# A change to a kernel

A Trainium2 kernel in raw Bass. Each change is traced through the code before it is run; then its result is given, and at the end why.

## The inputs

From the reference program:

~~~python
D_MODEL = 1024
BATCH = 1
SEQ = 512
DEPTH = 2
N_MIXERS = 2
N_META = 16
N_HEADS = 8
HEAD_DIM = D_MODEL // (2 * N_HEADS)
V_DIM = 2 * HEAD_DIM
CONV_WIDTH = 3
CONV_GROUPS = 8
D_FF = 4 * D_MODEL
Q_BLOCK = 128
RMS_EPS = 1e-6
N_ATTN_LAYERS = (DEPTH + 1) // 2
N_CONV_LAYERS = DEPTH // 2
DEPTH_2 = 1
CHUNK = 64
D_MIX = D_MODEL
D_POOL = D_MIX // 2
POOL_WINDOWS = (2, 4, 8, 16)
N_POOL_GROUPS = len(POOL_WINDOWS)
POOL_GROUP = D_POOL // N_POOL_GROUPS
D_RWKV = D_MIX - D_POOL
RWKV_HEAD = 64
N_RWKV_HEADS = D_RWKV // RWKV_HEAD
DECAY_LORA = 64
AAA_LORA = 64
D_SHIFT = 3 * D_RWKV + DECAY_LORA + AAA_LORA
D_IN = 2 * D_POOL + D_SHIFT + D_RWKV
NORM_EPS = 1e-6
GN_EPS = 64e-5
_drawn_inputs = setup_inputs
def setup_inputs(seed=0):
    out = dict(first_inputs(seed))
    for name, value in second_inputs(seed + 1).items():
        if name != "x":
            out[name + "_2"] = value
    return out
def setup_inputs(seed=0):
    import zlib
    import numpy as np
    out = dict(_drawn_inputs(seed))
    spreads = {}
    factors = {'pool_scale_2': 7.931,
     'a0_2': 6.386,
     'k_k_2': 21.71,
     'k_a_2': 3.415,
     'gn_gain_2': 6.109,
     'gn_bias_2': 28.195}
    for name, (base, spread) in spreads.items():
        noise = np.random.default_rng([zlib.crc32(name.encode()), seed]).standard_normal(out[name].shape)
        drawn = base * np.exp(spread * noise) if base else spread * noise
        out[name] = __import__('jax').numpy.asarray(drawn.astype(out[name].dtype))
    for name, factor in factors.items():
        out[name] = (out[name] * factor).astype(out[name].dtype)
    return out
~~~

## The kernel

This version passes the check below. Parts that the changes do not touch are left out, as marked.

~~~python
from contextlib import ExitStack
import math
import numpy as np
import concourse.bass as bass
from concourse import mybir
F32 = mybir.dt.float32
F32R = mybir.dt.float32r
ACT = mybir.ActivationFunctionType
ALU = mybir.AluOpType
P = 128
D = 1024
KT = D // P
META, SEQ = 16, 512
TOK = META + SEQ
# ... lines 15 to 20 left out
ALL = (0, TOK)
NEED = (META - (CW - 1), TOK)
OUT = (META, TOK)
SPLIT = META + SEQ // 2
BANK = 512
# ... lines 26 to 31 left out
C_IDENT, C_ONES, C_DIST = 0, P, 2 * P
C_BLK = C_DIST + TOK
# ... lines 34 to 37 left out
HD = 64
# ... lines 39 to 50 left out
def where(cols):
    a, b = cols
    off = BANK - SPLIT
    return [(a, SPLIT, a + off, BANK), (SPLIT, b, BANK, b + off)], slice(a + off, b + off)
def part(cols, half=None):
    return where(cols)[0] if half is None else [where(cols)[0][half]]
def block_part(cols, half=None):
    if cols[1] - cols[0] > BANK:
        return part(cols, half)
    mid = BANK + SPLIT - cols[0]
    return [[(*cols, BANK, 2 * BANK)], [(cols[0], SPLIT, BANK, mid)], [(SPLIT, cols[1], mid, 2 * BANK)]][
        0 if half is None else half + 1]
def block_slice(cols):
    p = block_part(cols)
    return slice(p[0][2], p[-1][3])
def tokens(cols, half=None, off=0):
    p = part(cols, half)
    return slice(p[0][0] - off, p[-1][1] - off)
# ... lines 69 to 80 left out
def square_slot(k, half):
    q = k + KT * half
    return q % 2, TOK // 2 * (q // 2 % 2)
def held(cols, j, half):
    w = cols[1] - cols[0]
    first = SPLIT - cols[0]
    if half is None:
        return [(j, 0, 0, w)] if w <= BANK else [(j, 0, 0, first), ((6, 7, 4, 5)[j], 0, first, w)]
    if half == 0:
        return [(j, 0, 0, first)]
    return [(j, first, first, w)] if w <= BANK else [((6, 7, 4, 5)[j], 0, first, w)]
def program(nc, xT, vecs, consts, mats, weights, out):
    NBLK = weights.shape[0]
    with ExitStack() as whole:
        def sb(name, shape, dt=F32, ctx=whole):
            return ctx.enter_context(nc.sbuf_tensor(name, shape, dt))
        def sem(name):
            return whole.enter_context(nc.semaphore(name))
        hres = sb("hres", [P, KT, TOK])
        vec = sb("vec", [P, V_END])
        con = sb("con", [P, C_END])
        raw = sb("raw", [P, 2, D])
        whi = sb("whi", [P, 4, D], F32R)
        wlo = sb("wlo", [P, 4, D], F32R)
        sq = sb("sq", [P, 2, TOK])
        acc = sb("acc", [P, TOK])
        rms = sb("rms", [P, TOK])
        rstd = sb("rstd", [P, 2, TOK])
        t1 = sb("t1", [P, 2, TOK])
        eps_t = sb("eps_t", [P, 2])
        warm = sb("warm", [P, 1])
        mat = sb("mat", [P, 2 * SEQ])
        first = ExitStack()
        xh = sb("xh", [P, KT, TOK], F32R, first)
        xl = sb("xl", [P, KT, TOK], F32R, first)
        NW = NEED[1] - NEED[0]
# ... lines 117 to 123 stand in the diff
            prob = sb("prob", [P, 2, 2, TOK], F32, attn)
# ... lines 125 to 131 stand in the diff
            coef = sb("coef", [P, 40], F32, attn)
# ... lines 133 to 139 stand in the diff
            ah.append(sb("ah1", [P, KT, NW], F32R, mlp))
            al.append(sb("al1", [P, KT, NW], F32R, mlp))
# ... lines 142 to 147 stand in the diff
                return sb(name, [P, *(shape or (NCH, CH))], F32, tri)
            def chain_mats(i):
                return [[mats_of(f"{n}{i}{x}") for x in range(2)] for n in ("MR", "BKt", "UV")]
            DL = [mats_of(f"DL{x}") for x in range(2)]
            Dm, Ya, Yb, Zb = (mats_of(n) for n in ("Dm", "Ya", "Yb", "Zb"))
            PB2, PB4 = (mats_of(n, 2, 2, 4, CH) for n in ("PB2", "PB4"))
            first_mats = chain_mats(0)
            MR, BKt, UV = zip(first_mats, chain_mats(1))
        second = ExitStack()
        x2h = sb("x2h", [P, KT, SEQ], F32R, second)
        x2l = sb("x2l", [P, KT, SEQ], F32R, second)
        sg, av, cs, Gp, Gt, Gi, k2 = (sb(n, [P, SEQ], F32, second) for n in ("sg", "av", "cs", "Gp", "Gt", "Gi", "k2"))
        kn, tw = acc[:, 0:SEQ], con[0:HD, C_DIST:C_DIST + SEQ]
        z = sb("z", [P, 13, 1 + SEQ], F32, second)
        zu = sb("zu", [P, 4, PAD + SEQ], F32, second)
        gate = sb("gate", [P, 8, SEQ], F32, second)
        BK = sb("BK", [P, PAIRS, NCH, 2, CH], F32, second)
        bonus = sb("bonus", [P, PAIRS, SEQ], F32, second)
        g_end = sb("g_end", [P, PAIRS, NCH], F32, second)
        Sg = sb("Sg", [P, CH], F32, second)
        ET, B8 = (b.rearrange("p (c t) -> p c t", t=CH) for b in (k2[:], z[:, 0, 1:]))
        second.close()
        at_ = sq[:, 0, 0:SEQ].rearrange("p (c t) -> p c t", t=CH)
        Wm = rstd[:, 1, 0:SEQ].rearrange("p (c t) -> p c t", t=CH)
        gn_y, gn_sd, gn_c = acc[:, 0:SEQ], rms[:, 0:SEQ], rstd[:, 0, 0:SEQ]
        G = [whole.enter_context(nc.psum_tensor(f"G{i}", [P, 2 * BANK], F32)) for i in range(2)]
        ST = whole.enter_context(nc.psum_tensor("ST", [P, 2 * BANK], F32))
        PO = whole.enter_context(nc.psum_tensor("PO", [P, BANK], F32))
        PV = whole.enter_context(nc.psum_tensor("PV", [P, BANK], F32))
# ... lines 177 to 180 left out
        hi_ready = sem("hi_ready"); lo_ready = sem("lo_ready")
        block_done = sem("block_done"); tile_out = sem("tile_out")
# ... lines 183 to 196 left out
        v_turned = sem("v_turned"); v_copied = sem("v_copied")
# ... lines 198 to 203 left out
        def S(name):
            if name not in sems:
                sems[name] = sem(name)
            return sems[name]
        def bank(n):
            return (G[0][:, 0:BANK], G[0][:, BANK:], G[1][:, 0:BANK], G[1][:, BANK:], ST[:, 0:BANK], ST[:, BANK:],
# ... lines 210 to 214 left out
        HALF = [slice(0, 4), slice(4, 8)]
        ROW = [slice(0, HD), slice(HD, P)]
        B_IN2, B_O2 = 192, 217
        ident = con[:, C_IDENT:C_IDENT + P]
# ... lines 219 to 244 left out
        def queries(i):
            return (0, META) if i == 0 else (META + P * (i - 1), P)
        def span(i):
            return META + P * i
        def score_start(i):
            return BANK - META if span(i) > BANK else BANK
# ... lines 251 to 256 left out
        def qkv_acc(s):
            return G[s % 2 if s < 3 else 0]
# ... lines 259 to 295 left out
        def alpha(p, x, c):
            return z[ROW[x], 1 + p, 1 + CH * c:1 + CH * c + CH]
        def rcv(p, x, c):
            return z[ROW[x], 5 + p, 1 + CH * c:1 + CH * c + CH]
# ... lines 300 to 303 left out
        def _(sp):
# ... lines 305 to 311 left out
            load_rows(1)
            sp.dma_start(con[:, 0:C_BLK], consts[:, 0:C_BLK]).then_inc(con_loaded, 16)
            for k in range(2, 5):
                load_rows(k)
            load_first(1)
            for k in range(5, KT):
                load_rows(k)
            sp.dma_start(con[:, C_BLK:], consts[:, C_BLK:]).then_inc(con2_loaded, 16)
            sp.dma_start(mat[:], mats).then_inc(mat_loaded, 16)
            def load(b, j, s):
                if isinstance(b, int) and b < 2:
                    return
                sp.wait_ge(lo_ready, b - 1)
                src = weights[b] if isinstance(b, int) else weights[bass.ds(b, 1)].rearrange("b p n -> p (b n)")
                sp.dma_start(raw[:, s % 2], src).then_inc(w_loaded[s % 2], 16)
            blocks(sp, 0, NBLK, load)
            for k in range(KT):
                sp.wait_ge(S("out_ready"), k + 1)
                sp.dma_start(out[k * P:(k + 1) * P, :], hres[:, k, META:]).then_inc(stored, 16)
            sp.wait_ge(stored, 16 * KT)
        @block.gpsimd
        def _(pool):
            def low(b, j, s):
                pool.wait_ge(hi_ready, b + 1)
                if not isinstance(b, int) or b >= 4:
# ... lines 337 to 342 stand in the diff
                done = b + HELD
            blocks(pool, done, B_O2 + 3 - done, low)
            pool.wait_ge(tile_out, B_IN2 + 17)
            pool.wait_ge(S("BK_ready"), 4 * PAIRS)
            pool.wait_ge(S("pads_set"), 3)
            pool.wait_ge(con2_loaded, 16)
            n = 0
            for g, w in enumerate(POOL_W):
                src = zu[:, g]
                for i in range(g + 1):
                    dst = t1[:, i % 2]
                    sh = 1 << i
                    if n:
                        pool.wait_ge(S("pool_step"), n)
                    nc.gpsimd.tensor_tensor(dst[:, PAD:], src[:, PAD:], src[:, PAD - sh:PAD + SEQ - sh], ALU.add)\
                        .then_inc(S("pool_step"), 1)
                    src = dst
                    n += 1
                mean = (Gt, Gi, cs, Gp)[g]
                fix = con[:, C_PFIX + 16 * g:C_PFIX + 16 * g + 16]
                pool.wait_ge(S("pool_step"), n)
                nc.gpsimd.tensor_tensor(src[:, PAD:PAD + 16], src[:, PAD:PAD + 16], fix, ALU.mult)\
                    .then_inc(S("pool_step"), 1)
                pool.wait_ge(S("pool_step"), n + 1)
                nc.gpsimd.tensor_scalar(mean[:], src[:, PAD:], 1.0 / w, None, ALU.mult).then_inc(S("pool_step"), 1)
# ... lines 368 to 372 left out
        def _(act):
            def split(b, s):
# ... lines 375 to 381 left out
            def step(b0, n, evac=None):
                def body(b, j, s):
                    if isinstance(b, int):
                        split(b + HELD, s)
# ... lines 386 to 403 left out
            def post_squares(b0, i, cols, layer, n):
                s = 2 * i + 2
                new = b0 + KT
                for j in range(KT - HELD):
                    split(b0 + j + HELD, j)
                    act.wait_ge(tile_out, b0 + j + 1)
# ... lines 410 to 413 left out
                def half_square_of(j, half):
                    c = tokens(cols, half, cols[0])
                    if half:
                        act.wait_ge(tile_out, b0 + j + 1)
# ... lines 418 to 423 left out
                def input_row(k, half):
                    if k < KT:
                        c = tokens(cols, half)
                        act.wait_ge(h_ready, 2 * KT * i + KT * half + k + 1)
                        hi = x2h[:, k, tokens(cols, half, META)] if layer == 2 else xh[:, k, c]
# ... lines 429 to 431 left out
                def input_square(k, half):
# ... lines 433 to 436 left out
                    nc.scalar.activation(t1[:, r, o:o + c.stop - c.start], hres[:, k, c], ACT.Square).then_inc(sq_ready, 1)
# ... lines 438 to 440 left out
                split(new, 0)
# ... lines 442 to 445 left out
                split(new + 1, 1)
# ... lines 447 to 449 left out
                split(new + 2, 2)
# ... lines 451 to 453 left out
                split(new + 3, 3)
# ... lines 455 to 462 left out
            def mlp(layer, cols, i, pre):
                b0 = B_MLP[layer]
                w = cols[1] - cols[0]
                for c in range(FF_CHUNKS + 1):
                    if c < FF_CHUNKS:
                        f = 5 * layer + c + 1
                        def up(b, j, s4):
                            act.wait_ge(tile_out, b + 1)
                            nc.scalar.activation(tile(ah[f % 2], j, slice(0, w)), t1[:, s4 % 2, 0:w], ACT.Square)\
                                .then_inc(a_hi, 1)
                            act.wait_ge(a_ready, j + (8 * f - 1))
                            nc.scalar.activation(act2[:, s4 % 2, 0:w], t1[:, s4 % 2, 0:w], ACT.Square)\
# ... lines 475 to 483 left out
            split(0, 0)
            for k in range(KT):
                act.wait_ge(h_loaded[k], 16)
                if k in (4, 6):
                    split(k // 2 - 1, k // 2 - 1)
# ... lines 489 to 496 left out
            def turned_weights(t):
                i = t % 5
                rows = queries(i)[1]
# ... lines 500 to 505 left out
                nc.scalar.activation(aT[0:META, t % 2, 0, 0:rows], mb[0:META, m0:m0 + rows], ACT.Copy).then_inc(at_copied, 1)
            def attended(t):
                h, i = divmod(t, 5)
                rows = queries(i)[1]
# ... lines 510 to 512 left out
                nc.scalar.activation(o_all[0:rows, h % 2, i, :], PV[0:rows, 0:P], ACT.Copy, scale=rden[0:rows, 0, t:t + 1])\
# ... lines 514 to 517 left out
                nc.scalar.activation(o_sq[0:rows, :], o_all[0:rows, h % 2, i, :], ACT.Square, accum_out=oss[0:rows, t:t + 1])\
                    .then_inc(oss_ready, 1)
            def exponentials(n):
                rows, w = queries(n % 5)[1], span(n % 5)
                for c in range(2):
# ... lines 523 to 525 left out
                    nc.scalar.activation(prob[0:rows, n % 2, c, 0:w], negs[0:rows, n % 2, c, 0:w], ACT.Exp, scale=-1.0,
                                         bias=nmax[0:rows, c, n:n + 1], accum_out=den[0:rows, c, n:n + 1])\
# ... lines 528 to 531 left out
            for s in range(TURNS):
                prev, cur = tiles(s - 1), tiles(s)
                if cur and s % 3 == 0:
                    h = s // 3 - 1
                    act.wait_ge(v_turned, h + 1)
                    if h >= 2:
                        act.wait_ge(o_ready, 5 * (h - 1))
                    nc.scalar.activation(vtok[:, h % 2, 1:5, :], G[1][:, BANK:].rearrange("p (j v) -> p j v", v=P), ACT.Copy)\
                        .then_inc(v_copied, 1)
                    nc.scalar.activation(vtok[0:META, h % 2, 0, :], G[1][0:META, 0:P], ACT.Copy).then_inc(v_copied, 1)
# ... lines 542 to 560 left out
                if s < 24:
                    split(s + 3, (s + 3) % 4)
# ... lines 563 to 567 left out
                if s % 3 == 2 and s < 24:
# ... lines 569 to 572 left out
                    nc.scalar.activation(biasT[:, h % 2], con[:, C_DIST:C_DIST + TOK], ACT.Copy, scale=slope)\
                        .then_inc(bias_ready, 1)
                if prev and prev[-1] % 5 == 4:
                    h = prev[-1] // 5
                    act.wait_ge(oss_ready, 5 * (h + 1))
                    hs = slice(5 * h, 5 * h + 5)
# ... lines 579 to 581 left out
            split(B_AO + 3, 3)
            post_squares(B_AO, 0, NEED, 0, 2)
            mlp(0, NEED, 1, (1, 0))
            for j in range(KT):
                for r in range(3):
                    b = B_CI + 3 * j + r
                    split(b + HELD, b % 4)
# ... lines 589 to 592 left out
            for j in range(25):
                split(B_IN2 + j + HELD, (B_IN2 + j) % 4)
                p, i = feature_step(j)
                if j == 1:
                    act.wait_ge(S("shifted"), 1)
                    nc.scalar.activation(tw[:], z[0:HD, 0, 1:], ACT.Tanh).then_inc(S("tanh_ready"), 1)
# ... lines 599 to 614 left out
                for n in {20: range(4), 21: (4,), 22: (5,), 23: (6,), 24: (7,)}.get(j, ()):
                    act.wait_ge(tile_out, B_IN2 + 18 + n)
# ... lines 617 to 620 left out
            def system(p, name, g):
                n2 = 2 * p + g + 1
                if name == "rv":
                    act.wait_ge(S("rv_turned"), p + 1)
                    for x in range(2):
                        nc.scalar.activation(UV[p % 2][x][ROW[1 - x]], chunks(bank(0))[ROW[1 - x]], ACT.Copy)\
# ... lines 627 to 648 left out
            def tail(p, name, c):
# ... lines 650 to 654 left out
                elif name == "sd":
                    act.wait_ge(S("var_ready"), p + 1)
                    nc.scalar.activation(gn_sd, bank(7), ACT.Sqrt, scale=1.0 / HD, bias=eps_t[:, 1:2])\
# ... lines 658 to 665 left out
            for steps in (STEPS, ENDS):
# ... lines 667 to 669 left out
                for kind, n, name, g in steps:
# ... lines 671 to 674 left out
                    elif kind == out_ and n % KT == KT - 1:
                        b = B_O2 + n // KT + 4
                        split(b, b % 4)
            last_high(KT - 1)
            for j in range(KT):
                act.wait_ge(tile_out, B_O2 + j + 1)
                if j >= 2:
                    act.wait_ge(psq_added, POST_ADD * 4 + j - 1)
                nc.scalar.activation(sq[:, j % 2, 0:SEQ], hres[:, j, META:], ACT.Square).then_inc(psq_ready, 1)
            stat_root(9, OUT)
        @block.vector
        def _(dve):
            def stat_recip(s, cols, half=None):
                c = tokens(cols, half)
                dve.wait_ge(rms_ready, stat_count(s, half))
                nc.vector.reciprocal(rstd[:, s % 2, c], rms[:, c]).then_inc(rstd_ready, 1)
            def low_x(f, layer, n, k, cols, half=None):
# ... lines 692 to 694 left out
                o = tokens(cols, half, META) if layer == 2 else c
# ... lines 696 to 705 left out
            def tile_to_m(j, acc_of, c, pos, before, count):
                mt = tile(m, j, c)
                if before is None:
                    nc.vector.tensor_copy(mt, acc_of[:, pos]).then_inc(count, 1)
                else:
                    dve.wait_ge(tile_out, j + (before + 1))
                    nc.vector.tensor_tensor(mt, acc_of[:, pos], mt, ALU.add).then_inc(count, 1)
            def out_tiles(b0, cols, before):
                def body(b, j, s):
                    dve.wait_ge(block_done, b + 1)
                    tile_to_m(j, G[s % 2], slice(0, cols[1] - cols[0]), block_slice(cols), before, tile_out)
# ... lines 717 to 721 left out
            def last_tiles(i, b0, cols, before, norm, pre):
                s = 2 * i + 1
                new = b0 + KT
                def half_tile(j, half):
# ... lines 726 to 730 left out
                    tile_to_m(j, bank(j - HELD), c, slice(0, c.stop - c.start), before, tile_out if half else half_out)
                def scaled(k, half):
                    o = tokens(cols, half, cols[0])
                    nc.vector.scalar_tensor_tensor(m[:, k, o], m[:, k, o], gain(*norm, k), rstd[:, s % 2, tokens(cols, half)],
# ... lines 735 to 747 left out
                for j in range(KT - HELD):
                    dve.wait_ge(block_done, b0 + j + 1)
                    tile_to_m(j, G[j % 2], slice(0, cols[1] - cols[0]), block_slice(cols), before, tile_out)
# ... lines 751 to 782 left out
            def held_tile(n, b, cols):
                if n < HELD:
                    return [(bank(g)[:, p0:p0 + o1 - o0], slice(o0, o1)) for g, p0, o0, o1 in held(cols, n, None)]
                return [(G[b % 2][:, block_slice(cols)], slice(0, cols[1] - cols[0]))]
            def mlp(layer, cols, s):
                b0 = B_MLP[layer]
                pos = block_slice(cols)
                w = cols[1] - cols[0]
                for c in range(FF_CHUNKS):
                    if c < FF_CHUNKS:
                        f = 5 * layer + c + 1
                        n0 = 32 * layer + 8 * c
                        def low(j, s4):
                            dve.wait_ge(a_hi, j + (8 * f + 1))
                            dve.wait_ge(sqr_ready, j + (n0 + 1))
                            nc.vector.tensor_tensor(tile(al[f % 2], j, slice(0, w)), act2[:, s4 % 2, 0:w],
                                                    tile(ah[f % 2], j, slice(0, w)).bitcast(F32), ALU.subtract)\
                                .then_inc(a_ready, 1)
                        def up(b, j, s4):
                            dve.wait_ge(block_done, b + 1)
                            if n0 or c or not isinstance(j, int) or j >= 2:
                                dve.wait_ge(sqr_ready, j + (n0 - 1))
                            pieces = [(G[s4 % 2][:, pos], slice(0, w))]
                            if c == 0:
                                pieces = held_tile(j, s4, cols)
                            for ps, o in pieces:
                                last = nc.vector.scalar_tensor_tensor(t1[:, s4 % 2, o], ps, 0.0,
                                                                      rstd[:, s % 2, cols[0] + o.start:cols[0] + o.stop],
                                                                      ALU.max, ALU.mult)
                            last.then_inc(tile_out, 1)
                            low(j, s4)
                        if c == 0:
                            for j in range(8):
                                up(b0 + UP[c] + j, j, (b0 + UP[c] + j) % 4)
                        else:
                            blocks(dve, b0 + UP[c], 8, up)
                    if 1 <= c < FF_CHUNKS:
                        out_tiles(b0 + DOWN[c - 1], cols, None if c == 1 else b0 + DOWN[c - 2])
            nc.vector.memset(eps_t[:, 0:1], EPS).then_inc(oss_set, 1)
            nc.vector.memset(eps_t[:, 1:2], GN_EPS).then_inc(oss_set, 1)
            nc.vector.memset(oss[:], 1.0).then_inc(oss_set, 1)
            nc.vector.memset(aT[:, :, 0, :], 0.0).then_inc(oss_set, 1)
            nc.vector.memset(vtok[:, :, 0, :], 0.0).then_inc(oss_set, 1)
            nc.vector.memset(o_sc[:, :, 0, :], 0.0).then_inc(oss_set, 1)
            nc.vector.memset(prob[:, 0, 1, 0:META], 0.0).then_inc(oss_set, 1)
            dve.wait_ge(oss_set, 7)
            dve.wait_ge(vec_loaded, 16)
            lam = vec[:, V_LAM:V_LAM + 256].rearrange("p (a b n) -> p a b n", a=2, b=2)
            for a in range(2):
                nc.vector.tensor_tensor_reduce(lamt[:, a, :], lam[:, a, 0, :], lam[:, a, 1, :], 1.0, 0.0, ALU.mult,
                                               ALU.add, lamd[:, a:a + 1]).then_inc(lam_prod, 1)
            nc.vector.tensor_scalar(gsub[:], vec[:, V_SUBLN:V_SUBLN + 1], 1.0 - LAM_INIT, None, ALU.mult)\
                .then_inc(lam_ready, 1)
            for k in range(KT):
                low_x(0, 0, 0, k, ALL)
            stat_recip(0, ALL)
            dve.wait_ge(lam_exp, 1)
            nc.vector.tensor_scalar(lamd[:, 4:5], lamd[:, 3:4], lamd[:, 2:3], -LAM_INIT, ALU.subtract, ALU.add)\
                .then_inc(lam_ready, 1)
            dve.wait_ge(rstd_ready, 1)
            dve.wait_ge(lam_ready, 2)
            _, pos = where(ALL)
            def scale_heads(h):
                hs = slice(5 * h, 5 * h + 5)
                dve.wait_ge(orms_ready, h + 1)
                nc.vector.reciprocal(orstd[:, hs], orms[:, hs]).then_inc(orstd_ready, 1)
                dve.wait_ge(orstd_ready, h + 1)
                if h >= 2:
                    dve.wait_ge(ot_ready, h - 1)
                for i in range(5):
                    rows = queries(i)[1]
                    t = 5 * h + i
                    nc.vector.tensor_scalar(o_sc[0:rows, h % 2, i, :], o_all[0:rows, h % 2, i, :], orstd[0:rows, t:t + 1],
                                            None, ALU.mult).then_inc(osc_ready, 1)
            def differences(t):
                i = t % 5
                rows, w = queries(i)[1], span(i)
                dve.wait_ge(prob_ready, 2 * t + 2)
                nc.vector.reciprocal(rden[0:rows, :, t:t + 1], den[0:rows, :, t:t + 1]).then_inc(coef_step, 1)
                dve.wait_ge(coef_step, 2 * t + 1)
                nc.vector.scalar_tensor_tensor(coef[0:rows, t:t + 1], rden[0:rows, 1, t:t + 1], lamd[0:rows, 4:5],
                                               den[0:rows, 0, t:t + 1], ALU.mult, ALU.mult).then_inc(coef_step, 1)
                dve.wait_ge(coef_step, 2 * t + 2)
                nc.vector.scalar_tensor_tensor(prob[0:rows, t % 2, 1, 0:w], prob[0:rows, t % 2, 1, 0:w],
                                               coef[0:rows, t:t + 1], prob[0:rows, t % 2, 0, 0:w],
                                               ALU.mult, ALU.add).then_inc(a_done, 1)
            def head_low(h):
                dve.wait_ge(a_hi, h + 1)
                nc.vector.scalar_tensor_tensor(al[0][:, h, :], ST[:, where(NEED)[1]], gsub[:, 0:1],
                                               ah[0][:, h, :].bitcast(F32), ALU.mult, ALU.subtract).then_inc(a_ready, 1)
            for s in range(TURNS):
                cur = tiles(s)
                if s % 3 == 2 and turned_head(s) is not None:
                    head_low(turned_head(s))
                for n in cur:
                    h, i = divmod(n, 5)
                    q0, rows = queries(i)
                    w = span(i)
                    sh = META + P * 3 - q0
                    dve.wait_ge(bias_ready, h + 1)
                    for c in range(2):
                        dve.wait_ge(scores_ready, 2 * n + c + 1)
                        if n >= 2:
                            dve.wait_ge(prob_ready, 2 * n + c - 3)
                        nc.vector.tensor_tensor_reduce(negs[0:rows, n % 2, c, 0:w], (G[1], ST)[c][0:rows, score_start(i):score_start(i) + w],
                                                       biasT[0:rows, h % 2, sh:sh + w], -1.0, 3e38, ALU.add, ALU.min,
                                                       nmax[0:rows, c, n:n + 1]).then_inc(negs_ready, 1)
                if s % 3 == 1 and 0 <= (s - 7) // 3 < HEADS - 1:
                    scale_heads((s - 7) // 3)
                for t in cur[:1]:
                    differences(t)
# ... lines 894 to 901 stand in the diff
            head_low(HEADS - 1)
            last_tiles(0, B_AO, NEED, None, (0, 1), (0, 2))
            mlp(0, NEED, 2)
            last_tiles(1, B_MLP[0] + DOWN[3], NEED, B_MLP[0] + DOWN[2], (0, 3), (1, 0))
            for j in range(KT):
                for r in range(3):
                    b = B_CI + 3 * j + r
                    dve.wait_ge(block_done, b + 1)
                    if j >= 1 and r == 0:
                        dve.wait_ge(conv_step, 5 * j)
                    for ps, o in held_tile(3 * j + r, b, NEED):
                        last = nc.vector.scalar_tensor_tensor(cb[:, r, o], ps, 1.0,
                                                              rstd[:, 0, NEED[0] + o.start:NEED[0] + o.stop],
                                                              ALU.mult, ALU.mult)
                    last.then_inc(tile_out, 1)
                dve.wait_ge(tile_out, B_CI + 3 * j + 3)
                taps = [vec[:, V_CONV + CW * j + i:V_CONV + CW * j + i + 1] for i in range(CW)]
                nc.vector.tensor_tensor(cb[:, 2, :], cb[:, 2, :], cb[:, 1, :], ALU.mult).then_inc(conv_step, 1)
                dve.wait_ge(conv_step, 5 * j + 1)
                y = m[:, j, 2:2 + SEQ]
                nc.vector.tensor_scalar(y, cb[:, 2, 0:SEQ], taps[0], None, ALU.mult).then_inc(conv_step, 1)
                dve.wait_ge(conv_step, 5 * j + 2)
                for i in (1, 2):
                    nc.vector.scalar_tensor_tensor(y, cb[:, 2, i:i + SEQ], taps[i], y, ALU.mult, ALU.add)\
# ... lines 926 to 938 left out
            nc.vector.memset(t1[:, :, 0:PAD], 0.0).then_inc(S("pads_set"), 1)
            dve.wait_ge(S("pads_set"), 3)
            for j in range(25):
# ... lines 942 to 944 left out
                for ps, _ in held_tile(j, b, OUT):
                    nc.vector.scalar_tensor_tensor(dst, ps, 1.0, rstd[:, 0, META:], ALU.mult, ALU.mult).then_inc(tile_out, 1)
                if 1 <= j <= 13:
                    i = j - 1
                    zi = z[:, Z_SLOT[i]]
                    dve.wait_ge(tile_out, b)
                    if i >= 2:
                        dve.wait_ge(S("shifted"), i - 1)
                    nc.vector.tensor_tensor(t1[:, i % 2, PAD:], zi[:, 0:SEQ], zi[:, 1:], ALU.subtract)\
                        .then_inc(S("shift_step"), 1)
                    dve.wait_ge(S("shift_step"), i + 1)
                    nc.vector.scalar_tensor_tensor(zi[:, 1:], t1[:, i % 2, PAD:], col(V_MU, Z_SLOT[i]), zi[:, 1:], ALU.mult,
# ... lines 957 to 996 left out
                elif i == 4:
# ... lines 998 to 1001 left out
                    for x in range(2):
                        r = ROW[x]
# ... lines 1004 to 1009 left out
            def system(p, name, k):
# ... lines 1011 to 1016 left out
                if name == "gram":
                    dve.wait_ge(S("gram_ready"), n2)
                    for x in range(2):
                        r = ROW[x]
# ... lines 1021 to 1031 left out
                elif name == "rv":
                    dve.wait_ge(S("gram_out"), 12 * (p + 1))
                    for x in range(2):
                        r = ROW[x]
                        eye = con[r, C_IDENT + HD * x:C_IDENT + HD * x + HD].unsqueeze(1).to_broadcast([HD, NCH, CH])
# ... lines 1037 to 1050 left out
            def tail(p, name, c):
                U = UV[p % 2]
                if name == "u":
                    if c == 0:
                        dve.wait_ge(S("q_out"), p + 1)
                        for x in range(2):
                            nc.vector.tensor_copy(U[x][ROW[x], 0, :], BK[ROW[x], p, 0, 0, :]).then_inc(S("u_out"), 1)
# ... lines 1058 to 1063 left out
                    for x in range(2):
                        nc.vector.tensor_tensor(U[x][ROW[x], c, :], bank(6)[ROW[x], 0:CH], BK[ROW[x], p, c, 0, :], ALU.add)\
# ... lines 1066 to 1076 left out
                elif name == "mu":
                    dve.wait_ge(S("yt_out"), p + 1)
                    dve.wait_ge(S("mu_ready"), p + 1)
                    nc.vector.scalar_tensor_tensor(gn_c, bank(7), -1.0 / HD, gn_y, ALU.mult, ALU.add)\
                        .then_inc(S("yc_ready"), 1)
                elif name == "norm":
                    if c < 4:
                        if c == 0:
                            dve.wait_ge(S("sd_ready"), p + 1)
                        q = slice(P * c, P * c + P)
# ... lines 1087 to 1122 left out
            for j in range(KT):
# ... lines 1124 to 1127 left out
                nc.vector.tensor_tensor(hres[:, j, META:], bank(j), hres[:, j, META:], ALU.add).then_inc(tile_out, 1)
# ... lines 1129 to 1132 left out
            for k in range(KT):
                nc.vector.scalar_tensor_tensor(hres[:, k, META:], hres[:, k, META:], col(V_FG, k), rstd[:, 1, META:], ALU.mult,
                                               ALU.mult).then_inc(S("out_ready"), 1)
        @block.tensor
        def _(pe):
            def stat_tile(s, k, cols, half=None):
# ... lines 1139 to 1141 left out
                for t0, t1_, p0, p1 in part(cols, half):
                    if s == 0:
                        squares = sq[:, k % 2, t0:t1_]
                    else:
                        r, o = square_slot(k, half)
                        squares = t1[:, r, o:o + t1_ - t0]
# ... lines 1148 to 1164 left out
            def some(to, w, ks, hi, lo, off, pieces):
                for k in ks:
                    ws = slice(k * P, k * P + P)
# ... lines 1168 to 1171 left out
            def begin(b):
                pe.wait_ge(lo_ready, b + 1)
                if not isinstance(b, int) or b >= 2:
                    pe.wait_ge(tile_out, b - 1)
            def first_blocks(i, b0, hi, lo, cols):
                s = 2 * i + 2
                off = META if hi is x2h else 0
                def rows(j, ks, half):
                    (g, p0, o0, o1), = held(cols, j, half)
                    some(bank(g), j, ks, hi, lo, off, [(cols[0] + o0, cols[0] + o1, p0, p0 + o1 - o0)])
                def start(j):
                    pe.wait_ge(lo_ready, b0 + j + 1)
                    pe.wait_ge(tile_out, b0 + j - 3)
                for half in range(2):
# ... lines 1186 to 1188 left out
                    for k in range(KT):
# ... lines 1190 to 1192 left out
                        for j in range(2):
                            rows(j, [k], half)
# ... lines 1195 to 1200 left out
                    for j in range(2, HELD):
# ... lines 1202 to 1205 left out
                        rows(j, range(KT), half)
                        if half:
                            last_of[0].then_inc(block_done, 1)
            def last_blocks(i, b0, hi, lo, cols):
                def rows(j, ks, half):
                    t = tokens(cols, half)
                    some(bank(j - HELD), j % 4, ks, hi, lo, cols[0], [(t.start, t.stop, 0, t.stop - t.start)])
                for j in range(HELD, KT):
                    pe.wait_ge(lo_ready, b0 + j + 1)
                    pe.wait_ge(tile_out, b0 + (HELD - 1 if j < HELD + 2 else HELD))
                    rows(j, range(KT), 0)
                    last_of[0].then_inc(half_done, 1)
                for j in range(HELD, KT):
                    pe.wait_ge(half_out, HELD * i + j - HELD + 1)
                    if j == HELD:
                        rows(j, range(3), 1)
                        post_stat(2 * i + 1, cols, 0)
                    rows(j, range(3 if j == HELD else 0, KT), 1)
                    last_of[0].then_inc(block_done, 1)
            def product(b0, n, ready, first, hi, lo, cols, off, stat=None, lead=False, start=None, end=None, skip=0):
                def body(b, j, s, lead=False):
                    begin(b)
                    for k in range(KT):
# ... lines 1229 to 1232 left out
                        some(G[s % 2], s, [k], hi, lo, META if hi is x2h else off, block_part(cols))
# ... lines 1234 to 1238 left out
                    first_blocks(start, b0, hi, lo, cols)
                    skip = HELD
                for j in range(skip, 4):
                    body(b0 + j, j, (b0 + j) % 4, j == 0)
                done = 4
                if n - 4 >= 8:
                    with pe.Fori(0, (n - 4) // 4) as i:
                        for u in range(4):
                            body(i * 4 + (b0 + 4 + u), i * 4 + (4 + u), (b0 + u) % 4)
                    done = 4 + (n - 4) // 4 * 4
                for j in range(done, n if end is None else n - HELD):
                    body(b0 + j, j, (b0 + j) % 4)
                if end is not None:
                    last_blocks(end, b0, hi, lo, cols)
            def scores(n):
                h, i = divmod(n, 5)
                q0, rows = queries(i)
                pe.wait_ge(tile_out, 3 * h + 2)
                for c in range(2):
                    if n >= 1:
                        pe.wait_ge(negs_ready, 2 * n + c - 1)
                    if c == 0:
                        pe.wait_ge(v_copied, 2 * (h + 1))
                    elif n == 0:
# ... lines 1263 to 1276 stand in the diff
                rows = queries(i)[1]
                pe.wait_ge(a_done, t + 1)
                if t >= 1:
                    pe.wait_ge(at_copied, t)
                    if i == 4:
                        pe.wait_ge(o_copied, t)
                pr = prob[:, t % 2, 1]
                for j in range(1, i + 1):
                    nc.tensor.transpose(PO[:, P * (j - 1):P * j], pr[:, META + P * (j - 1):META + P * j], ident)
                mb, m0 = meta_bank(i)
                if i:
                    last = nc.tensor.transpose(mb[0:META, m0:m0 + rows], pr[:, 0:META], ident)
                else:
                    last = nc.tensor.matmul(mb[0:META, m0:m0 + rows], pr[:, 0:META], ident[:, 0:rows], start=True, stop=True)
                last.then_inc(at_ready, 1)
            def values(t):
                h, i = divmod(t, 5)
                rows = queries(i)[1]
                pe.wait_ge(at_copied, t + 1)
                if t >= 1:
                    pe.wait_ge(o_copied, t)
                for j in range(i + 1):
                    last = nc.tensor.matmul(PV[0:rows, 0:P], aT[:, t % 2, j, 0:rows], vtok[:, h % 2, j, :],
                                            start=j == 0, stop=j == i)
                last.then_inc(o_ready, 1)
            def turn_values(h):
                pe.wait_ge(tile_out, 3 * h + 3)
# ... lines 1304 to 1312 stand in the diff
                for i in range(5):
                    q0, rows = queries(i)
                    p0 = q0 + BANK - SPLIT
                    if i:
                        last = nc.tensor.transpose(ST[:, p0:p0 + rows], o_sc[:, h % 2, i, :], ident)
                    else:
                        nc.tensor.matmul(ST[:, p0:p0 + rows], o_sc[:, h % 2, i, :], ident[:, 0:rows], start=True, stop=True)
                last.then_inc(ot_ready, 1)
            def quarter(s, i):
                ks = range(2 * i, 2 * i + 2)
                if s < 24:
                    if i == 0:
                        pe.wait_ge(lo_ready, s + 1)
                        if s >= 2:
                            pe.wait_ge(tile_out, s - 1 if s < 3 else s)
                    some(qkv_acc(s), s % 4, ks, xh, xl, 0, part(ALL))
                    if i == 3:
                        last_of[0].then_inc(block_done, 1)
                elif s - 24 == i:
                    if i == 0:
                        pe.wait_ge(lo_ready, B_AO + 1)
                        pe.wait_ge(tile_out, B_AO)
                    heads_out(0, ks)
            def heads_out(j, ks):
                pe.wait_ge(a_ready, ks[-1] + 1)
# ... lines 1338 to 1343 stand in the diff
                prev, cur = tiles(s - 1), tiles(s)
                if s % 3 == 0:
                    if cur:
                        turn_values(s // 3 - 1)
                    quarter(s, 0)
                    for n in cur[:1]:
                        scores(n)
                    quarter(s, 1)
                    for n in cur[1:]:
                        scores(n)
                    quarter(s, 2)
                    for t in prev:
                        turn_weights(t)
                    if s < TURNS - 1:
                        quarter(s, 3)
                    for t in prev:
                        values(t)
                    if s == TURNS - 1:
                        pe.wait_ge(lo_ready, B_AO + 2)
                        pe.wait_ge(negs_ready, 10 * HEADS)
                        heads_out(0, [HEADS - 2])
                        heads_out(1, range(HEADS - 1))
                        turn_head(HEADS - 1, s)
                        for j in range(2):
                            heads_out(j, [HEADS - 1])
# ... lines 1369 to 1415 left out
            for j in range(25):
# ... lines 1417 to 1428 left out
                if i == 0:
                    ps = slice(P * p, P * p + P)
# ... lines 1431 to 1435 left out
                    mm(bank(4), mat[0:HD, ps], tw[:]).then_inc(S("ww_ready"), 1)
                    mm(bank(5), mat[HD:P, ps], z[HD:P, 0, 1:]).then_inc(S("aa_ready"), 1)
# ... lines 1438 to 1447 left out
            def eye(x, c):
                return con[ROW[x], C_IDENT + HD * x:C_IDENT + HD * x + HD]
            def at4(b):
                return lambda x, c: bank(b + c // 4)[ROW[x], CH * (c % 4):CH * (c % 4) + CH]
            def at8(b, swap=False):
                return lambda x, c: bank(b)[ROW[1 - x if swap else x], CH * c:CH * c + CH]
            def of(t):
                return lambda x, c: t[ROW[x], c, :]
            def kind_of(t, kind):
                return lambda x, c: t[ROW[x], c // 4, kind, c % 4, :]
            def system(p, name, g):
                n2 = 2 * p + g + 1
                DT = lambda x, c: DL[x][ROW[x], c, :]
                LakT = lambda x, c: DL[x][ROW[1 - x], c, :]
                al = lambda x, c: alpha(p, x, c)
                halves = range(2)
                if name == "gram":
                    if p == 0 and g == 0:
                        pe.wait_ge(S("BK_ready"), 4 * PAIRS)
                        pe.wait_ge(tile_out, B_IN2 + 25)
                    elif p:
                        pe.wait_ge(S(("w_out", "bk_out")[g]), (1 + g) * p)
                    for c in range(4 * g, 4 * g + 4):
                        for x in range(2):
                            last = mm(bank(2 * (1 - x) + g)[:, 2 * CH * (c % 4):2 * CH * (c % 4 + 1)]
                                      .rearrange("p (k t) -> p k t", t=CH), BK[ROW[x], p, c].rearrange("p k t -> p (k t)"),
                                      z[ROW[x], 1 + p:6 + p:4, 1 + CH * c:1 + CH * c + CH])
                    last.then_inc(S("gram_ready"), 1)
                elif name == "lm":
                    if p:
                        pe.wait_ge(S(("q_out", "pt_out")[g]), p)
                    both(at4(4), al, lambda x, c: BK[ROW[x], p, c, x, :], g).then_inc(S("lm_ready"), 1)
                elif name == "rv":
                    pe.wait_ge(S("gram_out"), 12 * p + 6)
                    pe.wait_ge(S("bonus_ready"), PAIRS)
                    for h in halves:
                        last = both(at8(0, True), lambda x, c: z[ROW[x], 9 + p, 1 + CH * c:1 + CH * c + CH], eye, h)
# ... lines 1485 to 1490 left out
                elif name == "D2":
                    pe.wait_ge(S("gram_out"), 12 * p + 6 * (g + 1))
                    pe.wait_ge(S("D_out"), n2)
                    both(lambda x, c: bank(2 + g)[ROW[x], CH * (c % 4):CH * (c % 4) + CH], DT, of(Dm), g)
                    both(lambda x, c: bank(2 + g)[ROW[x], CH * (4 + c % 4):CH * (5 + c % 4)], of(Dm), DT, g)\
                        .then_inc(S("d2_ready"), 1)
                elif name == "bk":
                    pe.wait_ge(S("vt_out"), 2 * (p + 1))
                    pe.wait_ge(S("at_out"), p + 1)
                    for c in range(NCH):
                        for x in range(2):
                            last = nc.tensor.transpose(bank(x)[:, CH * c:CH * c + CH],
                                                       BK[ROW[x], p, c].rearrange("p k t -> p (k t)"), eye(x, c))
                    last.then_inc(S("bk_turned"), 1)
                elif name == "w":
                    pe.wait_ge(S("bk_out"), 2 * p + 1)
                    for h in halves:
                        last = both(at8(0), LakT, lambda x, c: UV[p % 2][x][ROW[1 - x], c, :], h)
                    last.then_inc(S("w_ready"), 1)
                elif name == "D4":
                    pe.wait_ge(S("d2_out"), n2)
                    both(lambda x, c: bank(2 + g)[ROW[x], CH * (c % 4):CH * (c % 4) + CH], kind_of(PB2, 1), kind_of(PB2, 0), g)
                    both(lambda x, c: bank(2 + g)[ROW[x], CH * (4 + c % 4):CH * (5 + c % 4)], kind_of(PB2, 0),
# ... lines 1514 to 1548 left out
            def from_state(p, c):
                for x in range(2):
                    mm(at8(7)(x, c), state(p, c)[ROW[x]], rcv(p, x, c), stop=False)
# ... lines 1552 to 1555 left out
            def tail(p, name, c):
                U = UV[p % 2]
                if name == "u" and c:
# ... lines 1559 to 1561 left out
                    for x in range(2):
                        last = mm(bank(6)[ROW[x], 0:CH], BK[ROW[x], p, c, 1, :], state(p, c)[ROW[x]])
                    last.then_inc(S("u_ready"), 1)
                    from_state(p, c)
                elif name == "s":
# ... lines 1567 to 1569 left out
                    for x in range(2):
                        last = mm(bank(6)[ROW[x], CH:2 * CH], BKt[p % 2][x][:, c, :], U[x][:, c, :])
# ... lines 1572 to 1587 left out
            def last_tile(i):
# ... lines 1589 to 1598 left out
                w, ws = (B_O2 + i // KT) % 4, slice(P * (i % KT), P * (i % KT) + P)
# ... lines 1600 to 1627 left out
def kernel(**inputs):
# ... lines 1629 to 1641 left out
    dist = np.arange(TOK)[None, :] - META - 3 * P - q
    dist = np.where(dist > 0, MASKED, dist)
    heads = np.kron(np.eye(2), np.ones((HD, HD)))
# ... lines 1645 to 1650 left out
    pos = np.arange(16)
    fix = np.concatenate([w / np.minimum(pos + 1, w) for w in POOL_W])
# ... lines 1653 to 1667 left out
    last = weight_blocks(a["w_out_2"][0])
    last = np.stack([last[o, :, k * P:k * P + P] for o, k in O2_TILES])
# ... lines 1670 to 1680 left out
~~~

## The check

Each version is built for the chip and then run in the instruction-level simulator with its race detector on. The run must end, and the outputs must be finite and agree with the reference within bounds. A version can fail by a data race, a semaphore race, a deadlock, NaN or inf, wrong values, a read of memory that it has not written, or a refusal by the build. The simulator fills memory that was never written with NaN and refuses most reads of bytes that still belong to an earlier tile.

## Change 1, to the kernel above

~~~diff
--- before.py
+++ after.py
@@ -117,7 +117,9 @@
         ah = [sb("ah0", [P, KT, NW], F32R, first)]
         al = [sb("al0", [P, KT, NW], F32R, first)]
         with ExitStack() as attn:
-            qT, kT, vT = (sb(n, [P, 2, TOK], F32, attn) for n in ("qT", "kT", "vT"))
+            qT = sb("qT", [P, 2, 2, TOK], F32, attn)
+            kT = sb("kT", [P, 2, TOK], F32, attn)
+            vT = sb("vT", [P, TOK], F32, attn)
             o_all = sb("o_all", [P, 2, 5, P], F32, attn)
             biasT = sb("biasT", [P, 2, TOK], F32, attn)
             negs = sb("negs", [P, 2, 2, TOK], F32, attn)
@@ -125,7 +127,6 @@
             aT = sb("aT", [P, 2, 5, P], F32, attn)
             vtok = sb("vtok", [P, 2, 5, P], F32, attn)
             o_sc = sb("o_sc", [P, 2, 5, P], F32, attn)
-            o_sq = sb("o_sq", [P, P], F32, attn)
             nmax = sb("nmax", [P, 2, 40], F32, attn)
             den = sb("den", [P, 2, 40], F32, attn)
             rden = sb("rden", [P, 2, 40], F32, attn)
@@ -133,7 +134,6 @@
             oss = sb("oss", [P, 40], F32, attn)
             orms = sb("orms", [P, 40], F32, attn)
             orstd = sb("orstd", [P, 40], F32, attn)
-            lamt = sb("lamt", [P, 2, 64], F32, attn)
             lamd = sb("lamd", [P, 8], F32, attn)
             gsub = sb("gsub", [P, 1], F32, attn)
         with ExitStack() as mlp:
@@ -142,6 +142,7 @@
             m = sb("m", [P, KT, NW], F32, mlp)
             cb = sb("cb", [P, 3, NW], F32, mlp)
             act2 = cb[:, 0:2]
+        o_sq, lamt = t1[:, 0, 0:P], t1[:, 1, 0:P].rearrange("p (a n) -> p a n", a=2)
         first.close()
         with ExitStack() as tri:
             def mats_of(name, *shape):
@@ -337,6 +338,8 @@
                     pool.wait_ge(block_done, b - 3)
                 nc.gpsimd.tensor_tensor(wlo[:, s], raw[:, s % 2], whi[:, s].bitcast(F32), ALU.subtract)\
                     .then_inc(lo_ready, 1)
+            for c in range(2):
+                nc.gpsimd.memset(qT[HD * (1 - c):HD * (2 - c), :, c, :], 0.0).then_inc(S("q_padded"), 1)
             done = 0
             for b in (B_MLP[0], B_CI, B_MLP[1], B_IN2):
                 blocks(pool, done, b - done, low)
@@ -894,8 +897,15 @@
                 if s < 24:
                     h, r = divmod(s, 3)
                     dve.wait_ge(block_done, s + 1)
-                    nc.vector.scalar_tensor_tensor((qT, kT, vT)[r][:, h % 2, :], qkv_acc(s)[:, pos], 0.125 if r == 0 else 1.0,
-                                                   rstd[:, 0, :], ALU.mult, ALU.mult).then_inc(tile_out, 1)
+                    if r == 0:
+                        for c in range(2):
+                            f = ROW[c]
+                            last = nc.vector.scalar_tensor_tensor(qT[f, h % 2, c, :], qkv_acc(s)[f, pos], 0.125, rstd[f, 0, :],
+                                                                  ALU.mult, ALU.mult)
+                        last.then_inc(tile_out, 1)
+                    else:
+                        nc.vector.scalar_tensor_tensor(kT[:, h % 2, :] if r == 1 else vT[:], qkv_acc(s)[:, pos], 1.0,
+                                                       rstd[:, 0, :], ALU.mult, ALU.mult).then_inc(tile_out, 1)
                 for t in cur[1:]:
                     differences(t)
             scale_heads(HEADS - 1)
@@ -1263,14 +1273,13 @@
                         pe.wait_ge(rms_ready, 1)
                     elif i == 4 and h >= 1:
                         pe.wait_ge(a_ready, h)
-                    f = slice(64 * c, 64 * c + 64)
                     ps = (G[1], ST)[c]
-                    qs = qT[f, h % 2, q0:q0 + rows]
+                    qs = qT[:, h % 2, c, q0:q0 + rows]
                     w = span(i)
                     split = w - BANK if w > BANK else 0
                     if split:
-                        nc.tensor.matmul(ps[0:rows, BANK - split:BANK], qs, kT[f, h % 2, 0:split], start=True, stop=True)
-                    nc.tensor.matmul(ps[0:rows, BANK:BANK + w - split], qs, kT[f, h % 2, split:w], start=True, stop=True)\
+                        nc.tensor.matmul(ps[0:rows, BANK - split:BANK], qs, kT[:, h % 2, 0:split], start=True, stop=True)
+                    nc.tensor.matmul(ps[0:rows, BANK:BANK + w - split], qs, kT[:, h % 2, split:w], start=True, stop=True)\
                         .then_inc(scores_ready, 1)
             def turn_weights(t):
                 i = t % 5
@@ -1304,9 +1313,9 @@
                 if h >= 1:
                     pe.wait_ge(negs_ready, 10 * h)
                 for j in range(4):
-                    nc.tensor.transpose(G[1][:, BANK + P * j:BANK + P * j + P], vT[:, h % 2, META + P * j:META + P * j + P],
+                    nc.tensor.transpose(G[1][:, BANK + P * j:BANK + P * j + P], vT[:, META + P * j:META + P * j + P],
                                         ident)
-                nc.tensor.transpose(G[1][0:META, 0:P], vT[:, h % 2, 0:META], ident).then_inc(v_turned, 1)
+                nc.tensor.transpose(G[1][0:META, 0:P], vT[:, 0:META], ident).then_inc(v_turned, 1)
             def turn_head(h, s):
                 pe.wait_ge(osc_ready, 5 * (h + 1))
                 pe.wait_ge(negs_ready, 10 * HEADS if s == TURNS - 1 else 2 * tiles(s)[0])
@@ -1338,6 +1347,7 @@
                 some(G[j], j, ks, ah[0], al[0], NEED[0], part(NEED))
                 if ks[-1] == HEADS - 1:
                     last_of[0].then_inc(block_done, 1)
+            pe.wait_ge(S("q_padded"), 2)
             pe.wait_ge(con_loaded, 16)
             product(B_QKV, 1, x_ready, 0, xh, xl, ALL, 0, 0, lead=True)
             for s in range(1, TURNS):
~~~

### Trace

1. The hunks, in order.
- a. `qT` becomes [P, 2, 2, TOK], `kT` stays [P, 2, TOK], `vT` becomes [P, TOK].
- b, c. `o_sq` and `lamt` lose their own tensors.
- d. `o_sq` becomes `t1[:, 0, 0:P]`, `lamt` becomes `t1[:, 1, 0:P]` viewed as [P, 2, 64].
- e. GpSimd: two memsets of `qT` halves, each incrementing the new `q_padded`.
- f. VectorE: the q evacuation splits into two 64-partition writes; v goes to the single `vT`.
- g. `scores`: both matmul operands use all 128 partitions.
- h. `turn_values` reads the single `vT`.
- i. TensorE waits `q_padded >= 2` before the first product.

2. Space. Before, per partition: 3 × 4224 + 512 + 512 = 13696 bytes. After: 8448 + 4224 + 2112 = 14784 bytes. Growth is 1088 bytes; the full total cannot be formed, since V_END and C_END are left out.

3. Padding and values. For c = 0 the memset covers partitions 64:128 of `qT[:, :, 0, :]`; for c = 1 partitions 0:64 of `qT[:, :, 1, :]`. VectorE writes `qT[ROW[0], h % 2, 0, :]` on 0:64 and `qT[ROW[1], h % 2, 1, :]` on 64:128. The four regions are disjoint and cover the tensor. For c = 0 the contraction over 128 rows is q[0:64]·k[0:64] plus 0·k[64:128], the old value, as `kT` is finite and wholly written. `pe.wait_ge(S("q_padded"), 2)` orders both memsets before any read in `scores`. The memsets are GpSimd's first instructions, target SBUF, and the next instruction, `low`, touches `wlo`, `raw`, `whi` only. Nothing waits in front of them, so no cycle forms.

4. The split q write. Each instruction has one PSUM input, `qkv_acc(s)[f, pos]`, and one SBUF input, `rstd[f, 0, :]`, with all operands starting at partition 0 or 64: legal. Only the second increments `tile_out`, so the count stays one per s. Is the c = 0 write covered by the c = 1 increment? The Trainium skill (PSUM — Partial Sum Buffer) states that VectorE's queue is strict FIFO; it does not state completion order for this engine. The passing `up` and conv evacuations carry one increment on the last piece, which shows a tolerance of the pattern but no rule. The reader waits `tile_out >= 3 * h + 2`, which is the k write, later in VectorE's program. This stays a small doubt.

5. Single `vT`: is the write of head h ordered behind the transposes of head h − 1? The write is at s = 3h + 2, after `dve.wait_ge(block_done, s + 1)`. The read is `turn_values(s // 3 - 1)` at s = 3h on TensorE, after `tile_out >= 3h`, which orders read after write as before. For h = 1: `turn_values(0)` at s = 3; the write at s = 5 waits `block_done >= 6`, incremented by the last matmul of `quarter(5, 3)`, later in TensorE's program. The Trainium skill (TensorE: Matmul & The Clock Gate) states that matmuls start and end in program order and that a transpose is a matmul. A second chain exists: VectorE waits `scores_ready` for tiles of head h − 1, and `scores` waits `v_copied >= 2 * (h + 1)`, which ScalarE raises after `act.wait_ge(v_turned, h + 1)`. For h = 7: read of head 6 at s = 21, write at s = 23 waiting `block_done >= 24`. The order holds. The `if cur:` guard depends on `tiles`, which is left out.

6. `lamt` in `t1[:, 1, 0:128]`. Both `tensor_tensor_reduce` writes come at VectorE's start, a = 0 in columns 0:64, a = 1 in 64:128, disjoint; nothing printed reads `lamt`. Does anything else use `t1` then? `stat_tile` with `s == 0` reads `sq`, not `t1`. The next writer of slot 1 is ScalarE's `input_square`: `nc.scalar.activation(t1[:, r, o:o + c.stop - c.start], hres[:, k, c], ACT.Square)`, after the attention. ScalarE has by then waited on `tile_out` counts raised by far later VectorE instructions; also `dve.wait_ge(lam_exp, 1)` points to a ScalarE wait on `lam_prod`, in lines left out. No conflict is shown here.

7. `o_sq` in `t1[:, 0, 0:128]`. Writer: ScalarE in `attended(t)`, `activation(o_sq[0:rows, :], ..., ACT.Square, accum_out=oss[...]).then_inc(oss_ready, 1)`, t = 0 to 39. Successive writes over `o_sq` are the same accesses under a new address; their waits (lines 514 to 517) are unchanged. No one reads `o_sq`. The new question: is the last write, t = 39, ordered before the next use of those bytes? `square_slot(0, 0)` gives q = 0, slot 0, offset 0, so the first input square writes `t1[:, 0, 0:SPLIT - 14]`, with SPLIT = 272: columns 0:258, overlapping `o_sq`. Both are ScalarE writes. Between them ScalarE runs `if prev and prev[-1] % 5 == 4:` with h = 7: `act.wait_ge(oss_ready, 5 * (h + 1))`, a wait for 40, the increment attached to the t = 39 write. That wait stands in the loop, before `post_squares(B_AO, 0, NEED, 0, 2)`, and closes the write-after-write.

8. Other users of `t1` after attention. TensorE's `stat_tile` reads follow `sq_ready`. VectorE's `up` writes `t1[:, s4 % 2, o]` in `mlp(0, NEED, 2)`; VectorE has passed `scale_heads(7)` with `dve.wait_ge(orms_ready, 8)`, raised by ScalarE after its wait for `oss_ready >= 40`. VectorE's `last_tiles` lines 735 to 747 and 751 to 782 are left out; they also follow `scale_heads(HEADS - 1)`. The later memset `t1[:, :, 0:PAD]` rewrites the pad columns, so stale squares do not enter the pooling. Whether ScalarE's opening lines 489 to 496 touch `t1` is not printed; the printed reader for stage 0 uses `sq`.

9. Shifted addresses. The `attn` scope shares bytes with the `mlp` scope, which opens at the same address: `ah1` (8 × 514 × 4 = 16448 bytes), then `al1`, `m`. Old layout: q, k, v at 0:12672, `o_all` from 12672. New: q, k, v at 0:14784, `o_all` from 14784, later tensors moved by 2112 or 1600 bytes. Does the first `mlp`-scope write meet a live attention tensor? That write is `tile_to_m` in `last_tiles(0, ...)`, after `head_low(HEADS - 1)`, which waits `a_hi >= 8`, after `turn_head(7)` read `o_sc`, and after `block_done >= b0 + j + 1`. `gsub` is last read by `head_low(7)` on VectorE; `heads_out(j, [HEADS - 1])` waits `a_ready >= 8` before raising `block_done`. All attention reads are behind those waits. The memset bytes in `qT` are reused by `ah1` after TensorE's `q_padded` wait and a long chain.

10. `scores` legality. `qs` is [128, rows], `kT` [128, ≤512], fp32, both from partition 0; i = 4 gives w = 528, split = 16, pieces of 16 and 512 columns. Outputs, banks and waits are unchanged, and the two row tiles have become one full tile, removing a hazard class. One new semaphore is added.

11. Weighing. No fault is certain from the printed lines. The riskiest new access is the `vT` write over the previous head's transposes, closed by `dve.wait_ge(block_done, s + 1)` and the `v_turned`, `v_copied`, `scores_ready` chain; next is `o_sq` against the input squares, closed by `act.wait_ge(oss_ready, 5 * (h + 1))`. Remaining possibilities: a build refusal for 1088 more bytes, or a race report on the uncounted c = 0 write. The version is expected to pass.

Verdict before the run: it passes the check (chance of passing: 80 in 100).

### Result

The version failed with a data race.

~~~text
RaceCondition: Serialization hazard (Pool instruction with Q7 core 0 writing SBUF partitions 64-79 then Pool instruction with Q7 core 4 writing SBUF partitions 64-79): the earlier instruction is Pool instruction #5 and engine Pool is only synchronized with Pool instructions through #4 when the current instruction issues; two Q7 cores both reading, or both writing, the same 16 SBUF partitions at the same time can corrupt data and hang the Pool engine (seen on trn2 hardware). Make the Pool engine wait for the earlier instruction's completion before it issues the current one.
Earlier instruction:
I-134 :  PL Memset out=[dt.float32@qT_set+135168:[[2112, 64], [1056, 2], [1, 528]]] mode=Const constant=0  update:S[q_padded]++1
Current instruction:
I-137 :  PL TensorTensor wait:S[hi_ready]>=1 out=[dt.float32r@wlo_set:[[4096, 128], [1, 1024]]] in=[dt.float32@raw_set:[[2048, 128], [1, 1024]], dt.float32@whi_set:[[4096, 128], [1, 1024]]] op=AluOpType.subtract  update:S[lo_ready]++1
~~~

## Trying a fix

The earlier instruction, Pool #5 (I-134), is the memset for c = 0: its offset 135168 is 64 × 2112, so it starts at partition 64. Cores are counted from there, and core 0 writes partitions 64-79. The current one, I-137, is the first subtraction in `low`, over 128 partitions from 0, where core 4 writes 64-79. Its wait, `hi_ready` >= 1, covers no memset, and Pool is synchronized only through #4. Step 3 looked at bytes alone, which are disjoint. The memset loop set this off; TensorE's wait for `q_padded` does not hold Pool. Pool must itself wait before `low`. The two memsets cover different partitions, so one wait for 2 after the loop serves. The other printed Pool operations all start at partition 0.

~~~diff
--- before.py
+++ after.py
@@ -341,4 +341,5 @@
             for c in range(2):
                 nc.gpsimd.memset(qT[HD * (1 - c):HD * (2 - c), :, c, :], 0.0).then_inc(S("q_padded"), 1)
+            pool.wait_ge(S("q_padded"), 2)
             done = 0
             for b in (B_MLP[0], B_CI, B_MLP[1], B_IN2):
~~~

The count of 2 is reached only when both memsets have completed, so every later Pool instruction issues behind them. Nothing else raises `q_padded`, and the memsets wait for no other engine, so the new wait adds no deadlock, bytes or semaphore. The first fault may have hidden another: `o_sq` and `lamt` now share `t1` with other writers, and the c = 0 query write has no increment of its own. These risks look modest. Chance of passing: 83 in 100.

The patched version passed the check.

The pass confirms that making Pool wait on `q_padded` removes the reported hazard, though the patched version was not run on a chip. It cures the fault and keeps the whole change. The c = 1 memset needed no wait of its own, since it starts at partition 0 and so do the printed Pool instructions that follow. The wait could also stand in `low`, before its first subtraction. Whether a left-out line uses `t1` while `o_sq` or `lamt` is being written cannot be read here; on that point only the simulated run speaks.

## Why change 1 failed

The deciding rule comes from the message: two Q7 cores must not both read, or both write, the same 16 partitions at once, even in different tensors. The Trainium skill (GPSIMD Engine Reference) says that consecutive Pool instructions are no barrier between cores. Before the change every `low` spanned partitions 0:128, so from one `low` to the next each partition kept its core. The message reports corruption and hangs on trn2 hardware; a chip was not run.

The trace in hindsight. Step 3 stopped short at "the next instruction, `low`, touches `wlo`, `raw`, `whi` only." Those words are true of the tensors, but the step took them to clear the memsets. It assumed that neighbours on GpSimd conflict only through shared bytes, and did not ask which core serves which partitions. The printed lines show a 64-partition write that starts at partition 64, then a 128-partition write whose only wait at b = 0 is `pool.wait_ge(hi_ready, b + 1)`. The skill's warning about consecutive Pool instructions would have raised the suspicion. Step 11 was therefore wrong to call the `vT` write the riskiest new access, and its list of remaining possibilities leaves out the memsets.

Step 9's "moved by 2112 or 1600 bytes" omits `lamd` and `gsub`, which move by 1088. Step 2's totals recount correctly. The doubts of steps 4 and 11 (the uncounted c = 0 write, the space, the single `vT`) stand unchanged in the patched version, which passed the check; none was the fault.

To carry over. When two GpSimd compute instructions have operands that start at different partitions, work out which core serves each group of 16 partitions that they share. If the cores differ and both read or both write that group, the later instruction must issue behind a wait for the earlier one's completion or an explicit drain, even when they touch different tensors; the same holds where it reads what another core wrote. Where each partition keeps its core, this rule asks for no wait.
